# A hybrid layer of convolution, pooling, gated projections and final normalisation

A Trainium2 kernel in Tile, and a series of changes to it. Each change is traced through the code, then its result is given.

The kernel normalises 1,104 token columns and projects them by `w_in` blocks. It first runs six whole blocks with `plain` and further ones in the loop over `BLOCKS`, then runs pairs of blocks by the seven-product scheme in `seven`, and last runs the output projections. Each float32 operand of `gemm` is split into a high and a low `float32r` part, and `pe` accumulates three products of them in PSUM banks of tag `bank2`. Convolution taps and pooling windows are queued with `push`, and `fill` emits them between products while the planned `clock["dve"]` lags `clock["pe"]`; stores given to `defer` are emitted by a later `step`. Tiles share the buffers of their tag in `wp`, `sl`, `sm` and `st`, so a load into a reused buffer waits for the last reader of the earlier tile, and intermediate results pass through DRAM tiles such as `d_raw`, `d_e` and `d_pool`. All five engines are given to `manual_schedule`, so the order in which the code emits instructions decides what stands ahead of what on each queue.

## The inputs

The reference program's inputs, by name, type and shape:

~~~text
x_prompt: float32 [1, 1024, 1024]
x_sample: float32 [8, 8, 1024]
state_conv: float32 [1, 8, 30, 1024]
state_pool: float32 [1, 8, 15, 1024]
meta_tokens: float32 [16, 1024]
norm_g: float32 [1, 1024]
w_in: float32 [1, 1024, 7168]
conv_w: float32 [1, 31, 1024]
conv_b: float32 [1, 1024]
ln_g: float32 [1, 1024]
ln_b: float32 [1, 1024]
w_conv_out: float32 [1, 1024, 1024]
w_pool_mix: float32 [1, 4, 256, 256]
pool_scale: float32 [1, 1024]
w_pool_out: float32 [1, 1024, 1024]
w_out: float32 [1, 1024, 1024]
final_g: float32 [1024]
~~~

## The kernel

This version passes the check below.

~~~python
from collections import deque
from contextlib import ExitStack
import concourse.bass as bass
import concourse.tile as tile
from concourse import mybir
from concourse._compat import with_exitstack
F32 = mybir.dt.float32
F32R = mybir.dt.float32r
AF = mybir.ActivationFunctionType
ALU = mybir.AluOpType
AX = mybir.AxisListType
P = 128
D = 1024
NK = D // P
NQ = NK // 2
META = 16
SEQ = 1024
TP = META + SEQ
DB, DS = 8, 8
TS = DB * DS
TALL = TP + TS
N1 = TALL // 3
T2 = TALL - META
CW = 31
CB = CW - 1
PB = 15
HM, HP, HS = META // 2, SEQ // 2, TS // 2
HT = HM + HP + HS
H2 = HP + HS
UNITS1 = ((0, HT // 2), (HT // 2, HT))
UNITS2 = ((HM, HM + H2 // 2), (HM + H2 // 2, HT))
UNITS3 = ((0, H2 // 2), (H2 // 2, H2))
ES = CB + DS
PS = PB + DS
WINDOWS = (2, 4, 8, 16)
RMS_EPS = 1e-6
LN_EPS = 1e-5
NSLOT, NWS, NOP, NZ = 34, 10, 6, 11
WARM = 8
NX = 6
BLOCKS = "g0 v0 p6 p7 " + " ".join(f"g{i} v{i}" for i in range(1, 8))
ORDER = "q0 q1 q2 q3 b0 b1 b2 b3 a0 a1 a2 a3 s0 s1 s2 s3"
LEAD_LOAD, LEAD_SUM, LEAD_SPLIT = 8, 5, 4
T_PRODUCT = 3.0
ON_DVE = ("q4",)
def t_op(n):
    return 0.22 + n / 960
VG, GG, SG, PG, PSG, GAG, GBG = (8 * i for i in range(7))
OFF_NG, OFF_CB, OFF_LG, OFF_LB, OFF_PS, OFF_CW = 0, 8, 16, 24, 32, 40
NPAR = 40 + NK * CW
@with_exitstack
def hybrid_trunk_kernel(
    ctx: ExitStack,
    tc: tile.TileContext,
    xT: bass.AP,
    xres: bass.AP,
    sconv: bass.AP,
    spool: bass.AP,
    par: bass.AP,
    fg: bass.AP,
    idn: bass.AP,
    w_in: bass.AP,
    w_co: bass.AP,
    w_mix: bass.AP,
    w_po: bass.AP,
    w_out: bass.AP,
    y_prompt: bass.AP,
    y_sample: bass.AP,
    o_cp: bass.AP,
    o_pp: bass.AP,
    o_cs: bass.AP,
    o_ps: bass.AP,
):
    nc = tc.nc
    act, dve, pe, pool, sp = nc.scalar, nc.vector, nc.tensor, nc.gpsimd, nc.sync
    const = ctx.enter_context(tc.tile_pool(name="const", bufs=1))
    wp = ctx.enter_context(tc.tile_pool(name="wp", bufs=1))
    sl = ctx.enter_context(tc.tile_pool(name="sl", bufs=NSLOT))
    sm = ctx.enter_context(tc.tile_pool(name="sm", bufs=2))
    dram = ctx.enter_context(tc.tile_pool(name="dram", bufs=1, space=bass.MemoryType.DRAM))
    ps2 = ctx.enter_context(tc.tile_pool(name="ps2", bufs=4, space=bass.MemoryType.PSUM))
    def slot(name, shape=(T2,), dt=F32):
        return sl.tile([P, *shape], dt, tag="slot", name=name, bufs=NSLOT)
    def bank2(name):
        return ps2.tile([P, 2, 512], F32, tag="bank2", name=name, bufs=4)
    ctx.enter_context(tc.manual_schedule(engines={e.engine for e in (act, dve, pe, pool, sp)}))
    pv = const.tile([P, NPAR], F32, name="pv")
    ones32 = slot("ones32", (P,))
    ones = const.tile([P, P], F32R, name="ones")
    pool.memset(ones32, 1.0 / D)
    pool.tensor_copy(ones, ones32)
    def col(off, i):
        return pv[:, off + i : off + i + 1]
    def split(dst_h, dst_l, src):
        act.copy(dst_h, src)
        dve.tensor_tensor(dst_l, src, dst_h.bitcast(F32), ALU.subtract)
    def split_dma(dst_h, dst_l, src):
        act.copy(dst_h, src)
        act.mul(dst_l, dst_h.bitcast(F32), -1.0)
        pool.dma_start(out=dst_l, in_=src, accum_op=ALU.add)
    def half_raw(name):
        return wp.tile([P, NQ, P], F32, tag="ws", name=name, bufs=NWS)
    def op_tile(name, shape):
        return wp.tile([P, *shape], F32R, tag="wop", name=name, bufs=NOP)
    def half(name, n=HT, dt=F32):
        return wp.tile([P, n], dt, tag="z", name=name, bufs=NZ, padded_shape=[P, HT])
    def half2(name, n):
        return half(name, n).rearrange("p (a b) -> p a b", a=2)
    def v3(ap, n):
        return ap.rearrange("p (a b) -> p a b", b=n)
    def gemm(out, w, xs, units, ks, first, last):
        for k in ks:
            for i, (a, b) in enumerate(((0, 0), (0, 1), (1, 0))):
                for u, (lo, hi) in enumerate(units):
                    pe.matmul(
                        out[:, u, : hi - lo],
                        w(k, a),
                        xs(k, b)[:, lo:hi],
                        start=first and k == ks[0] and i == 0,
                        stop=last and k == ks[-1] and i == 2,
                        skip_group_check=True,
                    )
    due = []
    clock = {"pe": 0.0, "dve": 0.0, "step": 0}
    def defer(steps, run):
        due.append((clock["step"] + steps, run))
    def step(us):
        clock["step"] += 1
        clock["pe"] += us
        for x in [x for x in due if x[0] <= clock["step"]]:
            due.remove(x)
            x[1]()
    def refine(r, a, t):
        dve.tensor_tensor(t, r, r, ALU.mult)
        dve.scalar_tensor_tensor(t, t, -0.5, a, ALU.mult, ALU.mult)
        dve.scalar_tensor_tensor(r, t, 1.5, r, ALU.add, ALU.mult)
    def totals(s, n, name):
        return total_products(total_parts(s, n, name), n, name)
    def total_parts(s, n, name):
        hl = [slot(f"sum{x}_{name}", (2, n), F32R) for x in "hl"]
        split(hl[0], hl[1], s)
        return hl
    def total_products(hl, n, name):
        out = slot(f"total_{name}", (2, n))
        for half in range(2):
            ps = bank2(f"pt{half}_{name}")
            for u in range(2):
                c = slice(u * n // 2, (u + 1) * n // 2)
                for i in range(2):
                    pe.matmul(ps[:, u, : n // 2], ones, hl[i][:, half, c], start=(i == 0), stop=(i == 1))
            act.copy(v3(out[:, half], n // 2), ps[:, :, : n // 2])
        return out
    def inv_root(a, n, eps, name):
        r, t = slot(f"ir_{name}", (2, n)), slot(f"it_{name}", (2, n))
        dve.tensor_scalar(t, a, eps, None, ALU.add)
        act.activation(r, t, AF.Ln)
        act.activation(r, r, AF.Exp, scale=-0.5)
        act.activation(t, r, AF.Square)
        dve.scalar_tensor_tensor(t, a, eps, t, ALU.add, ALU.mult)
        dve.tensor_scalar(t, t, -0.5, 1.5, ALU.mult, ALU.add)
        dve.tensor_tensor(r, r, t, ALU.mult)
        return r
    xs = [slot(f"x{k}", (2, HT)) for k in range(NK)]
    xg = [[slot(f"xg{h}{k}", (2, HT), F32R) for k in range(NK)] for h in range(2)]
    def scale_x(k, h, c):
        src = xs[k][:, h, c]
        hi, lo = xg[h][k][:, 0, c], xg[h][k][:, 1, c]
        act.mul(hi, src, col(OFF_NG, k))
        dve.scalar_tensor_tensor(lo, src, col(OFF_NG, k), hi.bitcast(F32), ALU.mult, ALU.subtract)
    warm = bank2("warm")
    for _ in range(WARM):
        pe.matmul(warm[:, 0, :P], ones32, ones32, start=True, stop=True)
    NF = 4
    d_raw = dram.tile([NK, P, 2, HT], F32, name="d_raw")
    w_raw = [[half_raw(f"raw_p{i}{b}") for b in range(2)] for i in range(NX)]
    ws = []
    for i in range(NX):
        ws.append([op_tile(f"w{s}_p{i}", (NK, P)) if i < 3 else slot(f"w{s}_p{i}", (NK, P), F32R) for s in "hl"])
    full = slice(0, HT)
    x_cuts = {0: [slice(*u) for u in UNITS1]}
    cuts = ((0, 1), (1, NQ), (NQ, NK))
    def raw_part(i, lo, hi):
        return w_raw[i][lo // NQ][:, lo % NQ : (hi - 1) % NQ + 1]
    def load_first(i, lo, hi):
        sp.dma_start(out=raw_part(i, lo, hi), in_=w_in[PG + i][:, lo:hi])
    def split_first(i, lo, hi):
        split(ws[i][0][:, lo:hi], ws[i][1][:, lo:hi], raw_part(i, lo, hi))
    def load_x(k, h, c):
        sp.dma_start(out=xs[k][:, h, c], in_=xT[k, :, h * HT + c.start : h * HT + c.stop])
    for lo, hi in cuts:
        load_first(0, lo, hi)
        if lo == 0:
            sp.dma_start(out=pv, in_=par)
        for c in x_cuts.get(lo, [full]):
            load_x(lo, 0, c)
        for i in range(1, NF):
            load_first(i, lo, hi)
        for k in range(lo + 1, hi):
            load_x(k, 0, full)
    for i in range(NF, NX):
        for lo in (0, NQ):
            load_first(i, lo, lo + NQ)
    for k in range(NK):
        load_x(k, 1, full)
    def keep_raw(j, h, ps):
        z = half(f"rawp{j}{h}")
        act.copy(v3(z, HT // 2), ps[:, :, : HT // 2])
        act.dma_start(out=d_raw[j][:, h], in_=z)
    def plain(out, w, h, ks):
        gemm(
            out,
            lambda k, s: w[s][:, k],
            lambda k, s: xg[h][k][:, s],
            UNITS1,
            ks,
            ks[0] == 0,
            ks[-1] == NK - 1,
        )
    every = tuple(range(NK))
    outs = [bank2(f"pp{i}0") for i in range(NF)]
    for lo, hi in cuts:
        for i in range(NF):
            split_first(i, lo, hi)
            if i == 0:
                for c in x_cuts.get(lo, [full]):
                    scale_x(lo, 0, c)
        for k in range(lo + 1, hi):
            scale_x(k, 0, full)
        for k in range(lo, hi):
            for i in range(NF):
                plain(outs[i], ws[i], 0, (k,))
    xsum = slot("xsum", (2, HT))
    for i in range(NF, NX):
        for lo in (0, NQ):
            split_first(i, lo, lo + NQ)
    for k in range(NK):
        scale_x(k, 1, full)
    def squares(ks):
        for k in ks:
            if k == 0:
                act.activation(xsum, xs[0], AF.Square)
            else:
                sq = slot(f"xsq{k}", (2, HT))
                act.activation(sq, xs[k], AF.Square)
                dve.tensor_tensor(xsum, xsum, sq, ALU.add)
    squares((0, 1))
    for i in range(NF):
        keep_raw(i, 0, outs[i])
    for i in range(NF, NX):
        ps = bank2(f"pp{i}0")
        plain(ps, ws[i], 0, every)
        outs.append(ps)
    squares((2, 3, 4, 5, 6, 7))
    for i in range(NF, NX):
        keep_raw(i, 0, outs[i])
    def plain1(i):
        outs[i] = bank2(f"pp{i}1")
        plain(outs[i], ws[i], 1, every)
    plain1(0)
    xtot = totals(xsum, HT, "x")
    rms = inv_root(xtot, HT, RMS_EPS, "x")
    keep_raw(0, 1, outs[0])
    hx = [[], []]
    def split_x(h, ks, how):
        for k in ks:
            t = slot(f"hx{h}{k}", (2, HT), F32R)
            how(t[:, 0], t[:, 1], xs[k][:, h])
            hx[h].append(t)
    def norm_x(ks):
        for k in ks:
            dve.scalar_tensor_tensor(xs[k], xs[k], col(OFF_NG, k), rms, ALU.mult, ALU.mult)
            split_x(0, (k,), split)
    plain1(1)
    keep_raw(1, 1, outs[1])
    plain1(2)
    norm_x((0,))
    keep_raw(2, 1, outs[2])
    norm_x((1, 2, 3))
    plain1(3)
    keep_raw(3, 1, outs[3])
    norm_x((4, 5, 6))
    plain1(4)
    keep_raw(4, 1, outs[4])
    norm_x((7,))
    split_x(1, (0, 1), split)
    plain1(5)
    keep_raw(5, 1, outs[5])
    split_x(1, (2, 3, 4, 5, 6, 7), split)
    todo = deque()
    def spend(n, count=1):
        clock["dve"] += count * t_op(n)
    def push(group, soon=False):
        todo.insert(1 if soon and todo else len(todo), deque(group))
    def fill(until=None):
        while todo and (until is None or clock["dve"] < until):
            if not todo[0]:
                todo.popleft()
                continue
            cost, run = todo[0].popleft()
            clock["dve"] += cost
            run()
    class Block:
        def __init__(self, src, name):
            self.name, self.src = name, src
        def load(self):
            self.raw = [half_raw(f"raw{b}_{self.name}") for b in range(2)]
            for b in range(2):
                sp.dma_start(out=self.raw[b], in_=self.src[:, b * NQ : (b + 1) * NQ])
        def split(self, how=split_dma):
            self.op = []
            for b in range(2):
                o = op_tile(f"w{b}_{self.name}", (2, NQ, P))
                how(o[:, 0], o[:, 1], self.raw[b])
                self.op.append(o)
        def __call__(self, k, s):
            return self.op[k // NQ][:, s, k % NQ]
    class Weights:
        def __init__(self, src, name):
            self.name = name
            a, b, c, d = (x[:, i * NQ : (i + 1) * NQ] for x in src for i in range(2))
            self.src = {"a": ("a", a), "q3": ("c", c), "q2": ("d", d), "b": ("b", b)}
            self.raw, self.op = {}, {}
        def load(self, what):
            if what in self.src:
                key, src = self.src[what]
                self.raw[key] = half_raw(f"{key}_{self.name}")
                sp.dma_start(out=self.raw[key], in_=src)
        def sum(self, what):
            sums = {"q3": (("q3", "a", "c"),), "q2": (("q1", "c", "d"), ("q2", "q1", "a")), "q4": (("q4", "q2", "b"),)}
            for key, x, y in sums.get(what, ()):
                self.raw[key] = half_raw(f"{key}_{self.name}")
                dve.tensor_tensor(self.raw[key], self.raw[x], self.raw[y], ALU.add)
                spend(512)
        def split(self, what):
            o = op_tile(f"wo{what}_{self.name}", (2, NQ, P))
            if what in ON_DVE:
                split(o[:, 0], o[:, 1], self.raw[what])
                spend(512)
            else:
                split_dma(o[:, 0], o[:, 1], self.raw[what])
            self.op[what] = o
    queue = []
    def prepare(t):
        for lead, f in (
            (LEAD_LOAD, Weights.load),
            (LEAD_SUM, Weights.sum),
            (LEAD_SPLIT, Weights.split),
        ):
            if 0 <= t + lead < len(queue):
                w, what = queue[t + lead]
                f(w, what)
    def product(out, w, t, units, first, last):
        prepare(clock["t"])
        gemm(out, lambda k, s: w[:, s, k], lambda k, s: t[k][:, s], units, tuple(range(NQ)), first, last)
        clock["t"] += 1
        step(T_PRODUCT)
    def seven(w, units, put):
        n = units[0][1] - units[0][0]
        name = w.name
        def product_of(out, what, t, first, last):
            product(out, w.op.pop(what), t_ops[t], units, first, last)
        def keep(what):
            z = half2(f"{what}_{name}", 2 * n)
            act.copy(z, x[:, :, :n])
            return z
        x = bank2(f"px_{name}")
        product_of(x, "a", "11", True, False)
        yield
        v = bank2(f"pv_{name}")
        product_of(v, "q3", "T3", True, False)
        yield
        y = bank2(f"py_{name}")
        act.copy(y[:, :, :n], x[:, :, :n])
        fill(clock["pe"])
        product_of(x, "q2", "T2", False, False)
        c2 = keep("c2")
        fill(clock["pe"])
        product_of(y, "b", "21", False, True)
        put(0, 0, y[:, :, :n])
        fill(clock["pe"])
        product_of(x, "q1", "T1", False, False)
        c4 = keep("c4")
        fill(clock["pe"])
        yield
        fill(clock["pe"] - t_op(2 * n))
        dve.scalar_tensor_tensor(c4, v[:, :, :n], -1.0, c4, ALU.mult, ALU.subtract)
        spend(2 * n)
        product_of(x, "q4", "22", False, True)
        put(0, 1, x[:, :, :n])
        yield
        fill(clock["pe"])
        product_of(v, "d", "T4", False, True)
        put(1, 1, c4)
        yield
        dve.scalar_tensor_tensor(c2, v[:, :, :n], -1.0, c2, ALU.mult, ALU.subtract)
        spend(2 * n)
        put(1, 0, c2)
        fill(clock["pe"])
    d_pool, d_q, d_sga, d_sgb, d_sa, d_c, d_tb = (
        dram.tile([NK, P, 2, H2], F32, name=f"d_{x}") for x in ("pool", "q", "sga", "sgb", "sa", "c", "tb")
    )
    st = ctx.enter_context(tc.tile_pool(name="st", bufs=2))
    def parts(z):
        return z[:, :HM], z[:, HM : HM + HP], z[:, HM + HP :]
    def parts4(z):
        return z[:, :HM], z[:, HM : HM + HP], v3(z[:, HM + HP :], DS)
    lraw = {}
    def pool_load(j):
        if j < NK:
            lraw[j] = [half(f"lraw{j}{h}") for h in range(2)]
            for h in range(2):
                sp.dma_start(out=lraw[j][h], in_=d_raw[j][:, h])
            lraw[j].append(st.tile([P, DB, PB], F32, tag="pst", name=f"pst{j}", bufs=3))
            sp.dma_start(out=lraw[j][2], in_=spool[j])
    def pool_work(j):
        w = WINDOWS[j // 2]
        cur = []
        def start():
            e = slot(f"pe{j}", (TP,))
            es = st.tile([P, DB, PS], F32, tag="pes", name=f"pes{j}", bufs=2)
            cur.extend((e, es, e, es))
            stage = lraw[j][2]
            for h in range(2):
                dst = (
                    e[:, h * HM : (h + 1) * HM],
                    e[:, META + h * HP : META + (h + 1) * HP],
                    es[:, h * DB // 2 : (h + 1) * DB // 2, PB:],
                )
                for o, r, f in zip(dst, parts4(lraw[j][h]), parts4(rms[:, h])):
                    if j < NX:
                        dve.tensor_tensor(o, r, f, ALU.mult)
                    else:
                        dve.tensor_copy(o, r)
            pool.tensor_copy(es[:, :, :PB], stage)
            pool.tensor_copy(stage, es[:, :, DS:])
            defer(2, lambda: sp.dma_start(out=o_pp[j], in_=e[:, TP - PB : TP]))
            defer(1, lambda: sp.dma_start(out=o_ps[j], in_=stage))
        def window(d):
            lo = 2 * d - 1
            s, ss = cur[2:]
            cur[2] = slot(f"pw{j}_{d}", (TP,))
            cur[3] = st.tile([P, DB, PS], F32, tag="pws", name=f"pws{j}_{d}")
            dve.tensor_tensor(cur[2][:, lo:], s[:, lo:], s[:, lo - d : TP - d], ALU.add)
            dve.tensor_tensor(cur[3][:, :, lo:], ss[:, :, lo:], ss[:, :, lo - d : PS - d], ALU.add)
        def last():
            e, es, s, ss = cur
            o = slot(f"pool{j}", (2, H2))
            dve.scalar_tensor_tensor(
                o[:, :, :HP], v3(s[:, META:], HP), 1.0 / w, v3(e[:, META:], HP), ALU.mult, ALU.subtract
            )
            for h in range(2):
                c = slice(h * DB // 2, (h + 1) * DB // 2)
                dve.scalar_tensor_tensor(
                    v3(o[:, h, HP:], DS), ss[:, c, PB:], 1.0 / w, es[:, c, PB:], ALU.mult, ALU.subtract
                )
            defer(1, lambda: sp.dma_start(out=d_pool[j], in_=o))
        work = [(0.0, lambda: pool_load(j + 1)), (2 * (t_op(HP) + 0.5), start)]
        d = 1
        while d < w:
            work.append((t_op(TP) + t_op(DB * PS), lambda d=d: window(d)))
            d *= 2
        work.append((t_op(SEQ) + t_op(TS), last))
        return work
    def flat(z):
        return z.rearrange("p a b -> p (a b)")
    def gate_pair(i, base, name, func, dst, keep=None, n=H2):
        def put(b, h, z):
            o = z
            if not b:
                o = half2(f"z{name}{i}{b}{h}", n)
            act.activation(o, z, func)
            if keep is None:
                act.dma_start(out=dst[2 * i + b][:, h], in_=flat(o))
            else:
                keep[2 * i + b, h] = flat(o)
        return [(w_in[base + 2 * i], w_in[base + 2 * i + 1], f"{name}{i}", UNITS2 if n == H2 else UNITS1, put)]
    glu_gate, pool_gate = {}, {}
    def value_pair(i):
        def put(b, h, z):
            glu(2 * i + b, h, glu_gate.pop((2 * i + b, h)), z)
            if (b, h) in ((0, 1), (1, 0)):
                Conv(2 * i + b)
        return [(w_in[VG + 2 * i], w_in[VG + 2 * i + 1], f"v{i}", UNITS1, put)]
    csum = []
    d_e = dram.tile([NK, P, CB + TP], F32, name="d_e")
    d_es = dram.tile([NK, P, DB, DS], F32, name="d_es")
    zeros = const.tile([P, CB], F32, name="zeros")
    pool.memset(zeros, 0.0)
    for i in range(NK):
        sp.dma_start(out=d_e[i][:, :CB], in_=zeros)
    class Conv:
        fetched, keep = [], False
        def __init__(self, i):
            self.i = i
            work = [(t_op(SEQ) if k else 0.75, lambda k=k: self.taps(k)) for k in range(CW)]
            work.insert(20, (0.0, self.join))
            work.insert(0, (0.0, self.sample_load))
            work += [(1.5, lambda b=b: self.sample(b)) for b in range(0, DB, 2)]
            push(work + [(0.0, self.store)])
            chunks.append(self)
            Conv.more()
        @staticmethod
        def more():
            for x in chunks:
                if len(Conv.fetched) < 2 and not hasattr(x, "e"):
                    Conv.fetched.append(x)
                    x.fetch()
        def fetch(self):
            i = self.i
            e = self.e = slot(f"ce{i}", (CB + TP,))
            sp.dma_start(out=e, in_=d_e[i])
            defer(3, lambda: sp.dma_start(out=o_cp[i], in_=e[:, TP : TP + CB]))
        def sample_load(self):
            i = self.i
            self.state = st.tile([P, DB, CB], F32, tag="cst", name=f"cst{i}", bufs=1)
            self.new = st.tile([P, DB, DS], F32, tag="csn", name=f"csn{i}", bufs=1)
            sp.dma_start(out=self.state, in_=sconv[i])
            sp.dma_start(out=self.new, in_=d_es[i])
        def join(self):
            i, state = self.i, self.state
            es = self.es = st.tile([P, DB, ES], F32, tag="ces", name=f"ces{i}", bufs=1)
            pool.tensor_copy(es[:, :, :CB], state)
            pool.tensor_copy(es[:, :, CB:], self.new)
            pool.tensor_copy(state, es[:, :, DS:])
            defer(1, lambda: sp.dma_start(out=o_cs[i], in_=state))
        def taps(self, k):
            i = self.i
            wk = col(OFF_CW, i * CW + k)
            s = v3(self.e[:, META + k : TP + k], HP)
            if k == 0:
                self.c = slot(f"c{i}", (2, H2))
            c = self.c[:, :, :HP]
            if k == 0:
                dve.tensor_scalar(c, s, wk, col(OFF_CB, i), ALU.mult, ALU.add)
            else:
                dve.scalar_tensor_tensor(c, s, wk, c, ALU.mult, ALU.add)
        def sample(self, b):
            i = self.i
            wk = pv[:, OFF_CW + i * CW : OFF_CW + (i + 1) * CW].unsqueeze(1).to_broadcast([P, DS, CW])
            tap = half(f"tap{i}{b}", 2 * DS * CW).rearrange("p (b t k) -> p b t k", b=2, t=DS)
            for b2 in range(2):
                src = self.es[:, b + b2, : DS + CW - 1]
                win = bass.AP(src.tensor, src.offset, [src.ap[0], [1, DS], [1, CW]])
                dve.tensor_tensor(tap[:, b2], win, wk, ALU.mult)
            cs = self.c[:, :, HP:]
            o = cs[:, b // 4, b % 4 * DS : (b % 4 + 2) * DS]
            dve.tensor_reduce(o, tap.rearrange("p b t k -> p (b t) k"), AX.X, ALU.add)
            if b == DB - 2:
                dve.tensor_scalar(cs, cs, col(OFF_CB, i), None, ALU.add)
        def store(self):
            Conv.fetched.remove(self)
            Conv.more()
            self.stored = not Conv.keep
            if self.stored:
                defer(2, self.put)
        def put(self):
            c = self.__dict__.pop("c")
            sp.dma_start(out=d_c[self.i], in_=c)
            if not csum:
                csum.append(dram.tile([P, 2, H2], F32, name="d_csum"))
                sp.dma_start(out=csum[0], in_=c)
            else:
                pool.dma_start(out=csum[0], in_=c, accum_op=ALU.add)
    chunks = []
    def glu(i, h, z, ps):
        dve.tensor_tensor(v3(z, HT // 2), ps, v3(z, HT // 2), ALU.mult)
        spend(HT)
        m, p, s = parts4(z)
        def out():
            lo = CB + META + h * HP
            sp.dma_start(out=d_e[i][:, lo : lo + HP], in_=p)
            sp.dma_start(out=d_e[i][:, CB + h * HM : CB + (h + 1) * HM], in_=m)
            sp.dma_start(out=d_es[i][:, h * DB // 2 : (h + 1) * DB // 2], in_=s)
        defer(1, out)
    sg = {}
    def put_block(kind, i, h, ps):
        if kind == "p":
            z = half(f"zp{i}{h}")
            act.copy(v3(z, HT // 2), ps)
            act.dma_start(out=d_raw[i][:, h], in_=z)
        elif kind == "g":
            sg[h] = half(f"zg{i}{h}")
            act.activation(v3(sg[h], HT // 2), ps, AF.Sigmoid)
        else:
            glu(i, h, sg.pop(h), ps)
    base = {"p": PG, "g": GG, "v": VG}
    blocks = [(b[0], int(b[1])) for b in BLOCKS.split()]
    ops = [Block(w_in[base[kind] + i], f"{kind}{i}") for kind, i in blocks]
    ops[0].load()
    ops[1].load()
    ops[0].split(split)
    t_ops = {"11": hx[0][:NQ], "21": hx[0][NQ:], "22": hx[1][NQ:]}
    def make_t(k, how):
        xa, xb = xs[k], xs[NQ + k]
        s3, s1, s2, s4 = (half(f"ts{i}{k}") for i in (3, 1, 2, 4))
        dve.tensor_tensor(s3, xb[:, 1], xa[:, 1], ALU.subtract)
        dve.tensor_tensor(s1, xa[:, 0], xa[:, 1], ALU.subtract)
        dve.scalar_tensor_tensor(s2, s1, -1.0, xb[:, 1], ALU.mult, ALU.subtract)
        dve.scalar_tensor_tensor(s4, s2, -1.0, xb[:, 0], ALU.mult, ALU.subtract)
        spend(HT, 4)
        for name, src in (("T3", s3), ("T2", s2), ("T1", s1), ("T4", s4)):
            t = slot(f"t{name}{k}", (2, HT), F32R)
            t_ops.setdefault(name, []).append(t)
            how(t[:, 0], t[:, 1], src)
    steps = {
        "g": lambda i: gate_pair(i, GG, "g", AF.Sigmoid, None, glu_gate, HT),
        "v": value_pair,
        "q": lambda i: gate_pair(i, PSG, "q", AF.Silu, None, pool_gate),
        "b": lambda i: gate_pair(i, GBG, "b", AF.Sigmoid, d_sgb),
        "a": lambda i: gate_pair(i, GAG, "a", AF.Sigmoid, d_sga),
        "s": lambda i: gate_pair(i, SG, "s", AF.Silu, d_sa),
    }
    pairs = []
    for name in ORDER.split():
        for r1, r2, name, units, put in steps[name[0]](int(name[1])):
            w = Weights((r1, r2), name)
            pairs.append((w, seven(w, units, put)))
    queue.append((pairs[0][0], "a"))
    for n, (w, _) in enumerate(pairs):
        queue += [(w, x) for x in ("q3", "q2", "b", "q1")]
        if n + 1 < len(pairs):
            queue.append((pairs[n + 1][0], "a"))
        queue += [(w, x) for x in ("q4", "d")]
    def of_half(t):
        return v3(t, H2 // 2)
    def fetch_half(src, h, name):
        t = half(f"{name}{h}", H2)
        sp.dma_start(out=t, in_=src[:, h])
        return t
    def gemm_half(name, w, xs, h, nk):
        ps = bank2(f"{name}{h}")
        gemm(ps, w, lambda k, s: xs[k][h][:, s], UNITS3, tuple(range(nk)), True, True)
        return ps[:, :, : H2 // 2]
    def operand(name, src, how):
        o = slot(name, (2, H2), F32R)
        how(o[:, 0], o[:, 1], src)
        return o
    class Mix:
        def __init__(self, g):
            self.g = g
            self.raw, self.x = {}, {}
        def load(self, h):
            for k in range(2):
                self.raw[k, h] = fetch_half(d_pool[2 * self.g + k], h, f"lp{2 * self.g + k}")
        def load_w(self):
            g = self.g
            self.wraw = half_raw(f"mraw{g}")
            sp.dma_start(out=self.wraw.rearrange("p k c -> p (k c)"), in_=w_mix[g].rearrange("p k c -> p (k c)"))
        def split_w(self):
            self.w = op_tile(f"m{self.g}", (2, 2, 2 * P))
            split(self.w[:, 0], self.w[:, 1], self.wraw.rearrange("p (k a) c -> p k (a c)", k=2))
            spend(512)
            del self.wraw
        def split(self, h):
            for k in range(2):
                self.x[k, h] = operand(f"px{2 * self.g + k}{h}", self.raw.pop((k, h)), split)
                spend(H2)
        def part(self, h, i):
            j = 2 * self.g + i
            ps = gemm_half(
                f"pmix{j}",
                lambda k, s: self.w[:, s, k, i * P : (i + 1) * P],
                [{h: self.x[k, h]} for k in range(2)],
                h,
                2,
            )
            step(1.5)
            return j, h, ps
        def gate(self, j, h, ps):
            z = pool_gate.pop((j, h))
            dve.scalar_tensor_tensor(of_half(z), ps, col(OFF_PS, j), of_half(z), ALU.mult, ALU.mult)
            spend(H2)
            defer(1, lambda: sp.dma_start(out=d_q[j][:, h], in_=z))
    po = [Block(w_po[d], f"po{d}") for d in range(NK)]
    co = [Block(w_co[d], f"co{d}") for d in range(NK)]
    pool_load(0)
    for j in range(NX):
        push(pool_work(j))
    for n, (kind, i) in enumerate(blocks):
        left = len(blocks) - n
        if n + 2 < len(blocks):
            ops[n + 2].load()
        if n + 1 < len(blocks):
            ops[n + 1].split(split)
            spend(512, 2)
        if left in (3, 2):
            make_t(3 - left, split_dma)
        if left == 1:
            for t in range(-LEAD_LOAD, -LEAD_SPLIT):
                prepare(t)
        for h in (0, 1) if left > 1 else (1, 0):
            ps = bank2(f"p{kind}{i}{h}")
            gemm(ps, ops[n], lambda k, s: hx[h][k][:, s], UNITS1, every, True, True)
            put_block(kind, i, h, ps[:, :, : HT // 2])
            step(2 * T_PRODUCT)
            if left == 1:
                for t in (-4, -3) if h else (-2, -1):
                    prepare(t)
                if h:
                    make_t(2, split)
                    make_t(3, split)
            if left > 1:
                fill(clock["pe"])
        if kind == "p":
            push(pool_work(i), soon=False)
        if kind == "v":
            Conv(i)
    clock["t"] = 0
    names = ORDER.split()
    first_q = names.index("q0")
    q, qraw = [], {}
    def load_q(j):
        qraw[j] = [fetch_half(d_q[j], h, f"lq{j}") for h in range(2)]
    def split_q(j):
        q.append([operand(f"q{j}{h}", z, split) for h, z in enumerate(qraw.pop(j))])
        spend(H2, 2)
    cur = pairs[0][1]
    next(cur), next(cur)
    after = iter(())
    mix = None
    for n in range(len(pairs)):
        nxt = pairs[n + 1][1] if n + 1 < len(pairs) else iter(())
        if mix:
            mix.split(0)
            mix.split_w()
            mix.load(1)
        if n + 1 == len(pairs):
            for j, t in enumerate((1, 1, 2, 2, 3, 4, 5, 5)):
                if j > 1:
                    defer(t - 2, lambda j=j: load_q(j)) if t > 2 else load_q(j)
                defer(t, lambda j=j: split_q(j))
            defer(1, po[0].load)
            defer(3, po[1].load)
            defer(5, lambda: po[0].split(split))
        next(after, None)
        next(cur)
        if mix:
            mix.gate(*mix.part(0, 0))
        next(nxt, None)
        if mix:
            mix.gate(*mix.part(0, 1))
            mix.split(1)
        next(cur)
        if mix:
            mix.gate(*mix.part(1, 0))
        if 0 <= n - first_q < 4:
            coming = Mix(n - first_q)
            coming.load(0)
            coming.load_w()
        else:
            coming = None
        if n + 2 == len(pairs):
            load_q(0)
            load_q(1)
        next(cur)
        tail = mix.part(1, 1) if mix else None
        next(nxt, None)
        if tail:
            mix.gate(*tail)
        mix = coming
        after, cur = cur, nxt
    next(after, None)
    Conv.keep = True
    conv, cx, lsa, norm = {}, [], {}, {}
    def load_sa(i):
        if i < NK:
            lsa[i] = [fetch_half(d_sa[i], h, f"lsa{i}") for h in range(2)]
    def load_conv(lo, hi):
        for i in range(lo, hi):
            if getattr(chunks[i], "stored", False):
                conv[i] = slot(f"lc{i}", (2, H2))
                sp.dma_start(out=conv[i], in_=d_c[i])
    def load_sum():
        norm["sum"] = slot("lcsum", (2, H2))
        sp.dma_start(out=norm["sum"], in_=csum[0])
    def sum_rest(i):
        if not chunks[i].stored:
            conv[i] = chunks[i].c
            dve.tensor_tensor(norm["sum"], norm["sum"], conv[i], ALU.add)
    def begin_totals(key, name, work):
        parts_ = total_parts(norm[key], H2, name)
        def run():
            norm[name] = total_products(parts_, H2, name)
            push(work)
        defer(1, run)
    def centre(i):
        if i < NK:
            dve.tensor_tensor(conv[i], conv[i], norm["mean"], ALU.subtract)
            norm[i] = slot("vsum" if i == 0 else f"csq{i}", (2, H2))
            act.activation(norm[i], conv[i], AF.Square)
        if i > 1:
            dve.tensor_tensor(norm[0], norm[0], norm.pop(i - 1), ALU.add)
    def root():
        norm["rstd"] = inv_root(norm["var"], H2, LN_EPS, "c")
        load_sa(0)
        load_sa(1)
    def branch_a(i):
        load_sa(i + 2)
        cx.append([])
        dve.tensor_tensor(conv[i], conv[i], norm["rstd"], ALU.mult)
        act.activation(conv[i], conv[i], AF.Silu, bias=col(OFF_LB, i), scale=col(OFF_LG, i))
        for h in range(2):
            dve.tensor_tensor(conv[i][:, h], conv[i][:, h], lsa[i][h], ALU.mult)
            cx[i].append(operand(f"cx{i}{h}", conv[i][:, h], split))
    finish_a = [(5.0, root)] + [(5.2, lambda i=i: branch_a(i)) for i in range(NK)]
    squares_ = [(2.7, lambda i=i: centre(i)) for i in range(NK + 1)]
    squares_.append((1.3, lambda: begin_totals(0, "var", finish_a)))
    push([(1.3, lambda i=i: sum_rest(i)) for i in range(NK)] + [(1.3, lambda: begin_totals("sum", "mean", squares_))])
    for d in range(NK):
        (po + co)[d + 2].load()
        lb = [fetch_half(d_sgb[d], h, f"lb{d}") for h in range(2)]
        (po + co)[d + 1].split(split)
        spend(512, 2)
        for h in range(2):
            ps = gemm_half(f"ppo{d}", po[d], q, h, NK)
            dve.tensor_tensor(of_half(lb[h]), ps, of_half(lb[h]), ALU.mult)
            spend(H2)
            defer(1, lambda d=d, h=h, z=lb[h]: sp.dma_start(out=d_tb[d][:, h], in_=z))
            step(2 * T_PRODUCT)
            if d == 0:
                load_conv(h * 4, h * 4 + 4)
                if h:
                    load_sum()
            else:
                fill(clock["pe"])
    while todo or due:
        fill()
        step(0.0)
    mx = []
    wo = {}
    ltb, lga = {}, {}
    def load_merge(d):
        ltb[d] = [fetch_half(d_tb[d], h, f"ltb{d}") for h in range(2)]
        lga[d] = [fetch_half(d_sga[d], h, f"lga{d}") for h in range(2)]
    def load_wo(k, tiles):
        wo[k] = []
        for n in range(2):
            raw = half_raw(f"rawo{k}{n}").rearrange("p a b -> p (a b)")
            sp.dma_start(out=raw, in_=w_out[k][:, n * 512 : (n + 1) * 512])
            t = tiles(n)
            split(t[0], t[1], raw)
            wo[k].append(t)
    def wo_op(k):
        def tiles(n):
            o = op_tile(f"wo{k}{n}", (2, 512))
            return o[:, 0], o[:, 1]
        return tiles
    def wo_slot(k):
        def tiles(n):
            o = slot(f"wo{k}{n}", (2, 512), F32R)
            return o[:, 0], o[:, 1]
        return tiles
    def wo_ws(k):
        def tiles(n):
            return [
                wp.tile([P, 512], F32R, tag="ws", name=f"wo{k}{n}{s}", bufs=NWS) for s in "hl"
            ]
        return tiles
    load_merge(0)
    for d in range(NK):
        if d + 1 < NK:
            load_merge(d + 1)
        if d + 2 < NK:
            co[d + 2].load()
        if d + 1 < NK:
            co[d + 1].split(split)
        if d == 6:
            load_wo(0, wo_ws(0))
        if d == 7:
            load_wo(1, wo_op(1))
        mx.append([])
        for h in range(2):
            ps = gemm_half(f"pco{d}", co[d], cx, h, NK)
            ga = lga[d][h]
            dve.tensor_tensor(of_half(ga), ps, of_half(ga), ALU.mult)
            dve.tensor_tensor(ga, ga, ltb[d][h], ALU.add)
            mx[d].append(operand(f"mx{d}{h}", ga, split))
            step(6.0)
            if d == 7 and h == 0:
                for k in range(2, 6):
                    load_wo(k, wo_slot(k))
    for k in range(6, NK):
        load_wo(k, wo_slot(k))
    fgb = slot("fgb", (D,))
    sp.dma_start(out=fgb, in_=fg.to_broadcast([P, D]))
    def finish(xr, halves_, dst, name):
        s4 = sm.tile([P, 5], F32, tag="s4", name=f"s4_{name}")
        rows = xr.shape[0]
        r, t, a0, a1, a = (s4[:rows, x : x + 1] for x in range(5))
        sq = slot(f"sq{name}", (D,))
        for ns, add in halves_:
            add()
            c = slice(ns[0] * 512, ns[-1] * 512 + 512)
            act.activation(sq[:rows, c], xr[:, c], AF.Square, accum_out=a1 if ns[0] else a0)
            if ns[0] == 0:
                dve.tensor_scalar(a, a0, 1.0 / D, RMS_EPS, ALU.mult, ALU.add)
            else:
                dve.scalar_tensor_tensor(a, a1, 1.0 / D, a, ALU.mult, ALU.add)
            dve.tensor_tensor(xr[:, c], xr[:, c], fgb[:rows, c], ALU.mult)
        act.activation(r, a, AF.Sqrt)
        dve.reciprocal(r, r)
        refine(r, a, t)
        for ns, _ in halves_:
            c = slice(ns[0] * 512, ns[-1] * 512 + 512)
            dve.tensor_scalar(xr[:, c], xr[:, c], r, None, ALU.mult)
            sp.dma_start(out=dst[:, c], in_=xr[:, c])
    def project(ps, passes, ns):
        for k in range(NK):
            for s, (x, w) in enumerate(passes):
                for n in ns:
                    pe.matmul(
                        ps[:, n - ns[0]],
                        x(k),
                        wo[k][n][w],
                        start=(k == 0 and s == 0),
                        stop=(k == NK - 1 and s == len(passes) - 1),
                    )
    def prompt_tile(i, parts_):
        lo = i % 4 * P
        xr = slot(f"xr{i}", (D,))
        sp.dma_start(out=xr, in_=xres[i * P : i * P + P])
        h, l = (lambda k, s=s: mx[k][i // 4][:, s, lo : lo + P] for s in range(2))
        def part(ns):
            def add():
                ps = bank2(f"pwo{i}_{ns[0]}")
                project(ps, ((h, 0), (h, 1), (l, 0)), ns)
                c = slice(ns[0] * 512, ns[-1] * 512 + 512)
                dve.tensor_tensor(v3(xr[:, c], 512), ps[:, : len(ns)], v3(xr[:, c], 512), ALU.add)
            return ns, add
        finish(xr, [part(ns) for ns in parts_], y_prompt[i * P : (i + 1) * P], f"{i}")
    both = slot("both", (D,), F32R)
    for k in range(NK):
        for s in range(2):
            o = both[:, k * P + s * TS : k * P + (s + 1) * TS]
            for h in range(2):
                act.copy(o[:, h * HS : (h + 1) * HS], mx[k][h][:, s, HP:].bitcast(F32))
    def sample_tile():
        xr = slot("xrs", (D,))
        sp.dma_start(out=xr[:TS], in_=xres[SEQ:])
        low = slot("low", (D,))
        hl = lambda k: both[:, k * P : (k + 1) * P]
        def add():
            ps = bank2("pwos")
            project(ps, ((hl, 0), (hl, 1)), range(2))
            act.copy(v3(low[:TS], 512), ps[TS:])
            dve.tensor_tensor(v3(xr[:TS], 512), ps[:TS], v3(xr[:TS], 512), ALU.add)
            dve.tensor_tensor(xr[:TS], xr[:TS], low[:TS], ALU.add)
        finish(xr[:TS], [(range(2), add)], y_sample, "s")
    for i in range(8):
        if i == 4:
            sample_tile()
        prompt_tile(i, (range(2),) if i < 7 else ((0,), (1,)))
_INS = ["xT", "xres", "sconv", "spool", "par", "fg", "idn", "w_in", "w_co", "w_mix", "w_po", "w_out"]
_OUTS = [(SEQ, D), (TS, D), (NK, P, CB), (NK, P, PB), (NK, P, DB, CB), (NK, P, DB, PB)]
def kernel(**inputs):
    import numpy as np
    import concourse.bacc as bacc
    from concourse.bass_utils import run_bass_kernel_spmd
    g = {k: np.asarray(v) for k, v in inputs.items()}
    def blocks(w):
        return np.ascontiguousarray(w.reshape(NK, P, -1, P).transpose(2, 1, 0, 3))
    def cols(v):
        return v.reshape(NK, P).T
    toks = np.concatenate([g["x_prompt"][0], g["x_sample"].reshape(TS, D)], axis=0)
    samp = g["x_sample"].reshape(TS, D)
    x_all = np.concatenate(
        [
            part[h * n : (h + 1) * n]
            for h in range(2)
            for part, n in ((g["meta_tokens"], HM), (g["x_prompt"][0], HP), (samp, HS))
        ],
        axis=0,
    )
    data = {
        "xT": np.ascontiguousarray(x_all.T).reshape(NK, P, TALL),
        "xres": np.ascontiguousarray(toks),
        "sconv": np.ascontiguousarray(g["state_conv"][0].reshape(DB, CB, NK, P).transpose(2, 3, 0, 1)),
        "spool": np.ascontiguousarray(g["state_pool"][0].reshape(DB, PB, NK, P).transpose(2, 3, 0, 1)),
        "par": np.ascontiguousarray(
            np.concatenate(
                [
                    cols(g["norm_g"][0]),
                    cols(g["conv_b"][0]),
                    cols(g["ln_g"][0]),
                    cols(g["ln_b"][0]),
                    cols(g["pool_scale"][0]),
                    g["conv_w"][0].reshape(CW, NK, P).transpose(2, 1, 0).reshape(P, NK * CW),
                ],
                axis=1,
            )
        ),
        "fg": np.ascontiguousarray(g["final_g"].reshape(1, D)),
        "idn": np.eye(P, dtype=np.float32),
        "w_in": blocks(g["w_in"][0]),
        "w_co": blocks(g["w_conv_out"][0]),
        "w_mix": np.ascontiguousarray(g["w_pool_mix"][0].reshape(4, 2, P, 2 * P).transpose(0, 2, 1, 3)),
        "w_po": blocks(g["w_pool_out"][0]),
        "w_out": np.ascontiguousarray(g["w_out"][0]).reshape(NK, P, D),
    }
    nc = bacc.Bacc("TRN2", target_bir_lowering=False, num_devices=1, dynamic_dma_scratch_size=1024)
    arrays, args = {}, []
    for name in _INS:
        a = data[name]
        arrays[f"in_{name}"] = a
        args.append(nc.dram_tensor(f"in_{name}", a.shape, mybir.dt.from_np(a.dtype), kind="ExternalInput").ap())
    for i, shape in enumerate(_OUTS):
        args.append(nc.dram_tensor(f"out_{i}", shape, F32, kind="ExternalOutput").ap())
    with tile.TileContext(nc) as tc:
        hybrid_trunk_kernel(tc, *args)
    r = run_bass_kernel_spmd(nc, [arrays], core_ids=[0]).results[0]
    o = [np.asarray(r[f"out_{i}"]) for i in range(len(_OUTS))]
    return (
        o[0].reshape(1, SEQ, D),
        o[1].reshape(DB, DS, D),
        np.ascontiguousarray(o[2].transpose(2, 0, 1)).reshape(1, 1, CB, D),
        np.ascontiguousarray(o[3].transpose(2, 0, 1)).reshape(1, 1, PB, D),
        np.ascontiguousarray(o[4].transpose(2, 3, 0, 1)).reshape(1, DB, CB, D),
        np.ascontiguousarray(o[5].transpose(2, 3, 0, 1)).reshape(1, DB, PB, D),
    )
~~~

## The check

Each version is built for the chip and then run in the instruction-level simulator with its race detector on. The run must end, and the outputs must be finite and agree with the reference within bounds. A version can fail by a data race (a PSUM bank conflict among them), a semaphore race, a deadlock, NaN or inf, wrong values, a read of memory that it has not written, or a refusal by the build. The simulator fills memory that was never written with NaN and refuses most reads of bytes that still belong to an earlier tile. Tile gives a tile its slot at its first write; tiles of one tag take their slots in the order in which the code first writes them, while other ready work may be reordered; a deadlock over slots is found when the kernel is built.

## Change 1, to the kernel above

~~~diff
--- before.py
+++ after.py
@@ -35,7 +35,7 @@
 WINDOWS = (2, 4, 8, 16)
 RMS_EPS = 1e-6
 LN_EPS = 1e-5
-NSLOT, NWS, NOP, NZ = 34, 10, 6, 11
+NSLOT, NWS, NOP, NZ = 35, 10, 6, 11
 WARM = 8
 NX = 6
 BLOCKS = "g0 v0 p6 p7 " + " ".join(f"g{i} v{i}" for i in range(1, 8))
@@ -85,7 +85,7 @@
         return ps2.tile([P, 2, 512], F32, tag="bank2", name=name, bufs=4)
     ctx.enter_context(tc.manual_schedule(engines={e.engine for e in (act, dve, pe, pool, sp)}))
     pv = const.tile([P, NPAR], F32, name="pv")
-    ones32 = slot("ones32", (P,))
+    ones32 = const.tile([P, P], F32, name="ones32")
     ones = const.tile([P, P], F32R, name="ones")
     pool.memset(ones32, 1.0 / D)
     pool.tensor_copy(ones, ones32)
~~~

The change raises `NSLOT` from 34 to 35 and moves `ones32` from the `slot` tag into a buffer of its own in `const`. Two things are to be checked: whether every tile of tag `slot` still finds a released slot at its first write, and whether all SBUF pools together fit in a partition beside the DMA scratch.

`slot("ones32", (P,))` was the first tile of its tag to be written. With `ones32` in `const`, the other `slot` tiles keep their order of first writes. One tile fewer now asks for one of 35 buffers instead of 34. No first write finds fewer released slots than it did before, so this place holds.

The largest `slot` tile is `(2, HT)`, 2 × 552 × 4 = 4,416 bytes, so `sl` takes 35 × 4,416 = 154,560. `wp` takes 20,480 for `ws`, 24,576 for `wop` and 24,288 for `z`, together 69,344. `const` holds 1,152 + 512 + 512 + 120 = 2,296, and `sm` holds 40. These come to 226,240 bytes before padding.

The Trainium skill's SBUF page gives 224 KiB per partition, and `dynamic_dma_scratch_size=1024` leaves 228,352. No more than 2,112 bytes remain. `st` is opened last and needs 1,440 + 1,472 + 1,472 + 960 + 256 + 1,216 = 6,816, so it cannot be placed.

Verdict: the build refuses it.

Result: the version was refused by the build.

~~~text
ValueError: Not enough space for pool "st" with 6.65625 kb per partition, max_allocated=0 in MemoryType.SB. There was 1.875 kb per partition left
  Pool allocated at kernel.py:402
  line 1009, in kernel: hybrid_trunk_kernel(tc, *args)
~~~

## Change 2, to the kernel above

~~~diff
--- before.py
+++ after.py
@@ -38,8 +38,8 @@
 NSLOT, NWS, NOP, NZ = 34, 10, 6, 11
 WARM = 8
 NX = 6
-BLOCKS = "g0 v0 p6 p7 " + " ".join(f"g{i} v{i}" for i in range(1, 8))
-ORDER = "q0 q1 q2 q3 b0 b1 b2 b3 a0 a1 a2 a3 s0 s1 s2 s3"
+BLOCKS = "g0 v0 p6 p7 g1 v1"
+ORDER = "g1 v1 g2 v2 g3 v3 q0 q1 q2 q3 b0 b1 b2 b3 a0 a1 a2 a3 s0 s1 s2 s3"
 LEAD_LOAD, LEAD_SUM, LEAD_SPLIT = 8, 5, 4
 T_PRODUCT = 3.0
 ON_DVE = ("q4",)
@@ -85,7 +85,7 @@
         return ps2.tile([P, 2, 512], F32, tag="bank2", name=name, bufs=4)
     ctx.enter_context(tc.manual_schedule(engines={e.engine for e in (act, dve, pe, pool, sp)}))
     pv = const.tile([P, NPAR], F32, name="pv")
-    ones32 = slot("ones32", (P,))
+    ones32 = const.tile([P, P], F32, name="ones32")
     ones = const.tile([P, P], F32R, name="ones")
     pool.memset(ones32, 1.0 / D)
     pool.tensor_copy(ones, ones32)
@@ -410,7 +410,7 @@
             lraw[j] = [half(f"lraw{j}{h}") for h in range(2)]
             for h in range(2):
                 sp.dma_start(out=lraw[j][h], in_=d_raw[j][:, h])
-            lraw[j].append(st.tile([P, DB, PB], F32, tag="pst", name=f"pst{j}", bufs=3))
+            lraw[j].append(st.tile([P, DB, PB], F32, tag="pst", name=f"pst{j}", bufs=2))
             sp.dma_start(out=lraw[j][2], in_=spool[j])
     def pool_work(j):
         w = WINDOWS[j // 2]
~~~

The change moves gate and value blocks 2 to 7 from `BLOCKS` into pairs run by `seven`, puts `ones32` in `const`, and gives `pst` two buffers. Two things are to be checked: whether each `Conv.fetch` of `d_e[i]` is issued after the writes `glu` defers, and whether each `pst` load is queued after the `o_ps` store that frees its buffer.

In the block loop `step` follows `put_block`, so both halves' `out` stand on `sp` before `Conv(0)` and `Conv(1)` fetch. A `Conv` made in `value_pair` precedes its second `out`, but `more` fetches only while `len(Conv.fetched) < 2`. `Conv(0)` costs 45.35 µs from `clock["dve"]` 70.8, so its `store` needs 116.1; the last `fill` before `Conv(3)` stops at 114. `Conv(1)` needs 67.2 more, with `pool_work(6)` and `pool_work(7)`, plus 27.8 charged by two gate-and-value couples: 211, against 198 before `Conv(7)`. Two chunks are therefore already fetched at every creation in `value_pair`. Later fetches come from `store`, for a chunk written in an earlier pair.

`pool_load(j+2)` opens `pool_work(j+1)` and reuses stage `j`, whose store is due one step after `start`. Lists 0 and 1 cost 5.79 µs: the first `fill` runs from 1.51 to 7.30 against 6, the second to 13.10 against 12. Later lists cost at least 7.51, and a block step adds only 6. A `step` therefore queues each store before that load.

A value pair holds at most five `z` tiles; four `lraw` halves and a tap make 10 of 11. `const` gains 512 bytes and `pst` gives back 480, so the pools ask for 228,160 bytes of 228,352 before padding.

Verdict: it passes the check.

Result: the version passed the check.

## Change 3, on top of change 2

~~~diff
--- before.py
+++ after.py
@@ -410,7 +410,7 @@
             lraw[j] = [half(f"lraw{j}{h}") for h in range(2)]
             for h in range(2):
                 sp.dma_start(out=lraw[j][h], in_=d_raw[j][:, h])
-            lraw[j].append(st.tile([P, DB, PB], F32, tag="pst", name=f"pst{j}", bufs=2))
+            lraw[j].append(st.tile([P, DB, PB], F32, tag="pst", name=f"pst{j}", bufs=3))
             sp.dma_start(out=lraw[j][2], in_=spool[j])
     def pool_work(j):
         w = WINDOWS[j // 2]
~~~

The change gives the tag `pst` three buffers instead of two and leaves `ones32` in `const`. Two things are to be checked: whether the third `pst` buffer fits in SBUF beside the other pools and the DMA scratch, and whether each load in `pool_load` follows, on the `sp` queue, the `o_ps` store that frees its buffer.

`const` holds `pv` with 288 × 4 = 1,152 bytes, `ones` and `ones32` with 512 each, and `zeros` with 120: 2,296 in all. `wp` takes 20,480 + 24,576 + 24,288 = 69,344, `sl` takes 34 × 4,416 = 150,144, and `sm` takes 40. Before padding that is 221,824. A partition has 224 KiB, and the scratch of 1,024 leaves 228,352, so no more than 6,528 bytes remain for `st`.

With `bufs=3`, `pst` takes 3 × 480 = 1,440; `pes` and `pws` take 1,472 each, `cst` 960, `csn` 256 and `ces` 1,216. `st` needs 6,816, at least 288 bytes more than is left.

On the queue, the load of stage `j` now needs only the store of stage `j-3`. Between `start` of that stage and the load lie the rest of its list and one whole list, at least 9.08 µs of charged work. A `fill` in the block loop covers at most 6, so a `step` queues the store first. That place holds, but `st` cannot be placed.

Verdict: the build refuses it.

Result: the version was refused by the build.

~~~text
ValueError: Not enough space for pool "st" with 6.65625 kb per partition, max_allocated=0 in MemoryType.SB. There was 6.1875 kb per partition left
  Pool allocated at kernel.py:402
  line 1009, in kernel: hybrid_trunk_kernel(tc, *args)
~~~

## Change 4, to the kernel above

~~~diff
--- before.py
+++ after.py
@@ -85,7 +85,7 @@
         return ps2.tile([P, 2, 512], F32, tag="bank2", name=name, bufs=4)
     ctx.enter_context(tc.manual_schedule(engines={e.engine for e in (act, dve, pe, pool, sp)}))
     pv = const.tile([P, NPAR], F32, name="pv")
-    ones32 = slot("ones32", (P,))
+    ones32 = const.tile([P, P], F32, name="ones32")
     ones = const.tile([P, P], F32R, name="ones")
     pool.memset(ones32, 1.0 / D)
     pool.tensor_copy(ones, ones32)
@@ -410,7 +410,7 @@
             lraw[j] = [half(f"lraw{j}{h}") for h in range(2)]
             for h in range(2):
                 sp.dma_start(out=lraw[j][h], in_=d_raw[j][:, h])
-            lraw[j].append(st.tile([P, DB, PB], F32, tag="pst", name=f"pst{j}", bufs=3))
+            lraw[j].append(st.tile([P, DB, PB], F32, tag="pst", name=f"pst{j}", bufs=2))
             sp.dma_start(out=lraw[j][2], in_=spool[j])
     def pool_work(j):
         w = WINDOWS[j // 2]
@@ -434,7 +434,7 @@
             pool.tensor_copy(es[:, :, :PB], stage)
             pool.tensor_copy(stage, es[:, :, DS:])
             defer(2, lambda: sp.dma_start(out=o_pp[j], in_=e[:, TP - PB : TP]))
-            defer(1, lambda: sp.dma_start(out=o_ps[j], in_=stage))
+            defer(2, lambda: sp.dma_start(out=o_ps[j], in_=stage))
         def window(d):
             lo = 2 * d - 1
             s, ss = cur[2:]
~~~

The change moves `ones32` into `const`, cuts `pst` to two buffers, and defers the `o_ps` store by two steps instead of one. Two things are to be checked: whether all pools fit in SBUF with `ones32` held throughout, and whether the `o_ps` store of each `stage` is queued on `sp` before the `pool_load` that reuses its buffer.

`ones32` adds 512 bytes to `const`, and the smaller `pst` gives back 8 × 15 × 4 = 480. `const` 2,296, `wp` 69,344, `sl` 150,144, `sm` 40 and `st` 6,336 come to 228,160 bytes of the 228,352 left by 224 KiB less the scratch, with 192 over for padding. The pools fit.

`pool_load(0)` takes one `pst` buffer before the block loop. At step 1, `clock["dve"]` is 1.51 and `clock["pe"]` 6. `fill` runs `pool_load(1)`, which takes the second buffer, then `start`, which defers the `o_ps[0]` store to step 3, and ends at 7.30. Step 2 does not emit that store; `fill` goes on to 12 and meets `pool_load(2)`.

Its load into a third `stage` stands on `sp` with two of two slots held. Stage 0 is freed by the store that step 3 queues behind this load. Stage 1 is freed by a store later still. By the Trainium skill's DMA page the issuing sequencer waits before dispatch, so `sp` never reaches either store. The load waits for the store, and the store for the load.

Verdict: it deadlocks.

Result: the version deadlocked.

~~~text
DeadlockException: Deadlock detected!
Tile pst2_1149 (needed by I-1150, InstDMACopy from kernel.py::414) is waiting for a slot of tag 'pst' of pool 'st' (bufs=2); all of that tag's slots are held by pst0_1006, pst1_1073.
If the tiles on a line above must be live at the same time, raise bufs= for their tag or give some of them another tag.
  line 1008, in kernel: with tile.TileContext(nc) as tc:
~~~

## Change 5, on top of change 2

~~~diff
--- before.py
+++ after.py
@@ -85,7 +85,7 @@
         return ps2.tile([P, 2, 512], F32, tag="bank2", name=name, bufs=4)
     ctx.enter_context(tc.manual_schedule(engines={e.engine for e in (act, dve, pe, pool, sp)}))
     pv = const.tile([P, NPAR], F32, name="pv")
-    ones32 = const.tile([P, P], F32, name="ones32")
+    ones32 = slot("ones32", (P,))
     ones = const.tile([P, P], F32R, name="ones")
     pool.memset(ones32, 1.0 / D)
     pool.tensor_copy(ones, ones32)
@@ -386,12 +386,13 @@
         dve.scalar_tensor_tensor(c4, v[:, :, :n], -1.0, c4, ALU.mult, ALU.subtract)
         spend(2 * n)
         product_of(x, "q4", "22", False, True)
+        fill(clock["pe"])
         put(0, 1, x[:, :, :n])
         yield
-        fill(clock["pe"])
         product_of(v, "d", "T4", False, True)
         put(1, 1, c4)
         yield
+        fill(clock["pe"] - T_PRODUCT)
         dve.scalar_tensor_tensor(c2, v[:, :, :n], -1.0, c2, ALU.mult, ALU.subtract)
         spend(2 * n)
         put(1, 0, c2)
@@ -410,7 +411,7 @@
             lraw[j] = [half(f"lraw{j}{h}") for h in range(2)]
             for h in range(2):
                 sp.dma_start(out=lraw[j][h], in_=d_raw[j][:, h])
-            lraw[j].append(st.tile([P, DB, PB], F32, tag="pst", name=f"pst{j}", bufs=2))
+            lraw[j].append(st.tile([P, DB, PB], F32, tag="pst", name=f"pst{j}", bufs=3))
             sp.dma_start(out=lraw[j][2], in_=spool[j])
     def pool_work(j):
         w = WINDOWS[j // 2]
@@ -479,7 +480,7 @@
         def put(b, h, z):
             glu(2 * i + b, h, glu_gate.pop((2 * i + b, h)), z)
             if (b, h) in ((0, 1), (1, 0)):
-                Conv(2 * i + b)
+                defer(1, lambda: Conv(2 * i + b))
         return [(w_in[VG + 2 * i], w_in[VG + 2 * i + 1], f"v{i}", UNITS1, put)]
     csum = []
     d_e = dram.tile([NK, P, CB + TP], F32, name="d_e")
~~~

The change returns `ones32` to tag `slot` and `pst` to three buffers, moves one `fill` call in `seven` and adds another, and defers `Conv` in `value_pair` by one step. Two things are to be checked: whether the deferred `Conv` runs after the `out` writes its fetch reads, and whether the work emitted by these `fill` calls never waits on a buffer released only by later instructions.

`glu` appends `out` to `due` for the next step, and `put` then appends `Conv` for the same step. `step` walks `due` in list order, so `out` goes first. The other half's `out` was appended at least a product earlier and has run. Any fetch of `d_e[i]` therefore stands behind all its writes, however many chunks are fetched.

The filled work takes `z`, `slot` and `st` tiles and no bank. Before `put(0, 1)`, a value pair holds `c2`, `c4` and three gates; four `lraw` halves and a tap make 10 of 11. At `fill(clock["pe"] - T_PRODUCT)` the fullest case comes as the last round of the pair loop finishes the pair before: eight `lq` halves, `c2` and a tap, again 10.

In `slot`, 12 `hx` and 16 `T` operands and two `ce` make 30. One tile awaiting its store and three pooling tiles make 34; two convolution results and two `Mix` operands also make 34. `cst` and `csn` are reused at the earliest some 20 µs after `join`, and `ces` at the next `join`. Every buffer needed is released by instructions already emitted.

Verdict: it passes the check.

Result: the version passed the check.

## Change 6, to the kernel above

~~~diff
--- before.py
+++ after.py
@@ -35,7 +35,7 @@
 WINDOWS = (2, 4, 8, 16)
 RMS_EPS = 1e-6
 LN_EPS = 1e-5
-NSLOT, NWS, NOP, NZ = 34, 10, 6, 11
+NSLOT, NWS, NOP, NZ = 35, 10, 6, 11
 WARM = 8
 NX = 6
 BLOCKS = "g0 v0 p6 p7 " + " ".join(f"g{i} v{i}" for i in range(1, 8))
@@ -410,7 +410,7 @@
             lraw[j] = [half(f"lraw{j}{h}") for h in range(2)]
             for h in range(2):
                 sp.dma_start(out=lraw[j][h], in_=d_raw[j][:, h])
-            lraw[j].append(st.tile([P, DB, PB], F32, tag="pst", name=f"pst{j}", bufs=3))
+            lraw[j].append(st.tile([P, DB, PB], F32, tag="pst", name=f"pst{j}", bufs=2))
             sp.dma_start(out=lraw[j][2], in_=spool[j])
     def pool_work(j):
         w = WINDOWS[j // 2]
@@ -434,7 +434,7 @@
             pool.tensor_copy(es[:, :, :PB], stage)
             pool.tensor_copy(stage, es[:, :, DS:])
             defer(2, lambda: sp.dma_start(out=o_pp[j], in_=e[:, TP - PB : TP]))
-            defer(1, lambda: sp.dma_start(out=o_ps[j], in_=stage))
+            defer(2, lambda: sp.dma_start(out=o_ps[j], in_=stage))
         def window(d):
             lo = 2 * d - 1
             s, ss = cur[2:]
~~~

The change raises `NSLOT` to 35, cuts `pst` to two buffers, and defers the `o_ps` store by two steps. Two things are to be checked: whether each `o_ps` store is queued on `sp` before the `pool_load` that needs its `stage` buffer, and whether the added `slot` buffer fits in SBUF with what the smaller `pst` gives back.

`pool_load(0)` and `pool_load(1)` take both `pst` buffers, the second in the `fill` at step 1. The same `fill` runs `start`, which defers the `o_ps[0]` store to step 3, and ends with `clock["dve"]` at 7.30. At step 2 the store is not due, and `fill` reaches `pool_load(2)`. Its load is queued on `sp` ahead of the store that would free stage 0, and stage 1's store comes later still. That is a circle over two slots.

For space, `pst` gives back 480 bytes while `sl` grows by 4,416. `const` 1,784, `wp` 69,344, `sl` 35 × 4,416 = 154,560 and `sm` 40 make 225,728 before padding. Of the 228,352 left by 224 KiB less the scratch, no more than 2,624 remain. `st` needs 960 + 1,472 + 1,472 + 960 + 256 + 1,216 = 6,336.

The pools are opened and closed under the `ExitStack` of `hybrid_trunk_kernel`, while scheduling is done on leaving `TileContext`. The missing space for `st` is therefore met before the circle.

Verdict: the build refuses it.

Result: the version was refused by the build.

~~~text
ValueError: Not enough space for pool "st" with 6.1875 kb per partition, max_allocated=0 in MemoryType.SB. There was 2.375 kb per partition left
  Pool allocated at kernel.py:402
  line 1009, in kernel: hybrid_trunk_kernel(tc, *args)
~~~

## Change 7, on top of change 5

~~~diff
--- before.py
+++ after.py
@@ -386,13 +386,12 @@
         dve.scalar_tensor_tensor(c4, v[:, :, :n], -1.0, c4, ALU.mult, ALU.subtract)
         spend(2 * n)
         product_of(x, "q4", "22", False, True)
-        fill(clock["pe"])
         put(0, 1, x[:, :, :n])
         yield
+        fill(clock["pe"])
         product_of(v, "d", "T4", False, True)
         put(1, 1, c4)
         yield
-        fill(clock["pe"] - T_PRODUCT)
         dve.scalar_tensor_tensor(c2, v[:, :, :n], -1.0, c2, ALU.mult, ALU.subtract)
         spend(2 * n)
         put(1, 0, c2)
@@ -480,7 +479,7 @@
         def put(b, h, z):
             glu(2 * i + b, h, glu_gate.pop((2 * i + b, h)), z)
             if (b, h) in ((0, 1), (1, 0)):
-                defer(1, lambda: Conv(2 * i + b))
+                Conv(2 * i + b)
         return [(w_in[VG + 2 * i], w_in[VG + 2 * i + 1], f"v{i}", UNITS1, put)]
     csum = []
     d_e = dram.tile([NK, P, CB + TP], F32, name="d_e")
@@ -692,8 +691,10 @@
         for h in (0, 1) if left > 1 else (1, 0):
             ps = bank2(f"p{kind}{i}{h}")
             gemm(ps, ops[n], lambda k, s: hx[h][k][:, s], UNITS1, every, True, True)
+            step(2 * T_PRODUCT)
+            if kind == "v":
+                fill(clock["pe"])
             put_block(kind, i, h, ps[:, :, : HT // 2])
-            step(2 * T_PRODUCT)
             if left == 1:
                 for t in (-4, -3) if h else (-2, -1):
                     prepare(t)
@@ -705,7 +706,7 @@
         if kind == "p":
             push(pool_work(i), soon=False)
         if kind == "v":
-            Conv(i)
+            defer(1, lambda i=i: Conv(i))
     clock["t"] = 0
     names = ORDER.split()
     first_q = names.index("q0")
~~~

The change restores the `fill` calls in `seven` and the immediate `Conv` in `value_pair`, and in the block loop runs `step` before `put_block`, with a `fill` between for values, and defers `Conv`. Two things are to be checked: whether `Conv.fetch` from `value_pair` follows the `out` writes to `d_e[i]`, and whether the block loop's deferred `Conv` runs after both halves' `out`.

`put` in `value_pair` calls `Conv` before the second half's `out` has run, but `more` fetches only while `len(Conv.fetched) < 2`. Chunks 0 and 1 are fetched at steps 5 and 13. Before the first pair `clock["dve"]` is 76.65, and `Conv(0)` has 39.45 of its 45.35 µs left. Its `store` needs 116.1, and the last `fill` before `Conv(3)` stops at 114. `Conv(1)` stands behind `pool_work(6)` and `pool_work(7)`; these and itself add 67.2, and two gate-and-value couples charge 27.8: 211, against 198 before `Conv(7)`. No creation in `value_pair` fetches. A later `store` takes the oldest chunk, written in an earlier pair.

In the block loop `put_block` now follows `step`, so `out` falls due one step on. For `v0` the halves' `out` are due at steps 4 and 5, and `Conv(0)` is appended after both, due at 5. For `v1` they are due at 12 and 13, and `Conv(1)` at 13, the first product's `step`. `step` walks `due` in list order, and `i=i` fixes the index. Both fetches follow both writes. The new `fill` at `v1` takes a slot for the result of `Conv(0)`; with 16 `hx`, eight `T` operands, four `xs` and one `ce` that is 30 of 34.

Verdict: it passes the check.

Result: the version passed the check.
